# Decoder layers: mixer, cross-attention, feed-forward, convolution and shared-key attention

A Trainium2 kernel in Tile, and a series of changes to it. Each change is traced through the code, then its result is given.

Most activations are kept as feature-by-token tiles of 128 partitions, and each operand of the projections is split into a high and a low part that `mm3` combines in three PE products. Projection weights stream through three `wraw` slots and four `whi` and `wlo` slots; ScalarE makes the high part and VectorE the low part. Products land in eight PSUM banks under the tags `mm`, `sc`, `tr` and `po`, which `ps_tile` takes by name and `mm_tile` and `at_tile` hand out by the rotating lists in `turn`. Between `order_pe()` and `free_pe()` the PE runs in code order, and `tick` fires the `chain` entries that place a norm's sums and rows between the matmuls of other work. The framework derives the semaphores, and a tile gets its slot at its first write, once every reader of the slot's earlier tile is done.

## The kernel

This version passes the check below. Parts that the changes do not touch are left out, as marked.

~~~python
import math
from contextlib import ExitStack
import numpy as np
import concourse.bass as bass
import concourse.tile as tile
from concourse import mybir
from concourse._compat import with_exitstack
F32 = mybir.dt.float32
F32R = mybir.dt.float32r
AF = mybir.ActivationFunctionType
ALU = mybir.AluOpType
P = 128
S = 512
D = 1024
KT = D // P
NT = S // P
DFF = 2816
FT = DFF // P
FH = FT // 2
MEM = 256
NEG = -1.0e30
FLOOR = 1.0e29
NSA_H = 8
BUCKETS = 32
CMP_N = 31
BW = 640
WB = (3, 4)
LAG = 3
XORDER = "Q0 Q1 Q2 P3 Q3 P4 S0 P5 S1 V0 Q4 Q5 P6 S2 V1 Q6 P7 Q7 S3 V2 V3"
WHOLE = slice(0, S)
HALVES = (slice(0, S // 2), slice(S // 2, S))
VECS = [
# ... lines 33 to 44 left out
VW = _o
@with_exitstack
def kernel_body(ctx: ExitStack, tc: tile.TileContext, t: dict, out: bass.AP, stop=None):
    nc = tc.nc
    const = ctx.enter_context(tc.tile_pool(name="const", bufs=1))
    act_p = ctx.enter_context(tc.tile_pool(name="act_p", bufs=1))
    wp = ctx.enter_context(tc.tile_pool(name="wp", bufs=3))
    dramp = ctx.enter_context(tc.tile_pool(name="dramp", bufs=1, space=bass.MemoryType.DRAM))
    uid = [0]
    def nm(s):
        uid[0] += 1
        return f"{s}_{uid[0]}"
    psum = ctx.enter_context(tc.tile_pool(name="psum", bufs=1, space=bass.MemoryType.PSUM))
    banks = {"mm": 2, "sc": 3, "tr": 2, "po": 1}
    turn = {"mm": ["mm", "tr", "mm", "tr", "po"], "at": ["sc"]}
    def ps_tile(tag):
        return psum.tile([P, 512], F32, tag=tag, bufs=banks[tag], name=nm(tag))
    def next_tile(kind):
        turn[kind].append(turn[kind].pop(0))
        return ps_tile(turn[kind][-1])
    def mm_tile():
        return next_tile("mm")
    def at_tile():
        return next_tile("at")
    def f32(ap):
        return ap.bitcast(F32)
    nhalf = const.tile([P, 4], F32, name="nhalf")
    nc.gpsimd.memset(nhalf, -0.5)
    nc.scalar.activation(const.tile([P, 4], F32, name="warm0"), nhalf, AF.Copy)
    vec = const.tile([P, VW], F32, name="vec")
    nc.scalar.dma_start(vec, t["vecs"])
    def load_x():
        xa = act_p.tile([P, KT, S], F32, name=nm("x"), tag="x")
        return xa, [xa[:, j] for j in range(KT)]
# ... lines 79 to 81 left out
    for j in range(KT):
        nc.sync.dma_start(x[j], t["xT"][j * P : (j + 1) * P, :])
        if j == KT - 2:
            w_next.append(wp.tile([P, D], F32, tag="wraw", bufs=WB[0], name="w_next"))
            nc.sync.dma_start(w_next[0], t["w_in_f"][1])
        if j == 0:
            w_first = wp.tile([P, D], F32, tag="wraw", bufs=WB[0], name="w_first")
# ... lines 89 to 91 left out
    ident = const.tile([P, P], F32, name="ident")
    nc.sync.dma_start(ident, t["ident"])
    tri = const.tile([P, P], F32, name="tri")
    nc.sync.dma_start(tri, t["tri"])
    t_strict = const.tile([P, P], F32, name="t_strict")
    nc.sync.dma_start(t_strict, t["tri_strict"])
    ones = const.tile([P, P], F32, name="ones")
    nc.vector.memset(ones, 1.0)
    def v(name, j):
        o = VOFF[name] + j
        return vec[:, o : o + 1]
    last_hi = [None]
    def split(src, hi, lo, scale=None, pieces=1, hp=1):
        if scale is None:
            w = src.shape[-1] // hp
            for c in range(hp):
                sl = slice(c * w, (c + 1) * w) if hp > 1 else slice(None)
                last_hi[0] = nc.scalar.activation(hi[:, sl], src[:, sl], AF.Copy)
            w = src.shape[-1] // pieces
            for c in range(pieces):
                sl = slice(c * w, (c + 1) * w) if pieces > 1 else slice(None)
                nc.vector.tensor_tensor(lo[:, sl], src[:, sl], f32(hi[:, sl]), ALU.subtract)
        else:
            nc.scalar.activation(hi, src, AF.Copy, scale=scale)
            nc.vector.scalar_tensor_tensor(lo, src, scale, f32(hi), ALU.mult, ALU.subtract)
    def load_w(ap, width, raw=None, pieces=1, hp=1):
        if raw is None:
            raw = wp.tile([P, width], F32, tag="wraw", bufs=WB[0], name=nm("wraw"))
            nc.sync.dma_start(raw, ap)
        hi = wp.tile([P, width], F32R, tag="whi", bufs=WB[1], name=nm("whi"))
        lo = wp.tile([P, width], F32R, tag="wlo", bufs=WB[1], name=nm("wlo"))
        split(raw, hi, lo, pieces=pieces, hp=hp)
        return hi, lo
    def mm3(ps, lh, ll, rh, rl, start, stop):
        nc.tensor.matmul(ps, lh, rh, start=start, stop=False)
        nc.tensor.matmul(ps, lh, rl, start=False, stop=False)
        nc.tensor.matmul(ps, ll, rh, start=False, stop=stop)
    chain = []
    pe_order = ExitStack()
    def tick():
        if chain:
            chain[0][0] -= 1
            if chain[0][0] == 0:
                chain.pop(0)[1]()
    def order_pe():
        pe_order.enter_context(tc.manual_schedule(engines={mybir.EngineType.PE}))
    def free_pe():
        while chain:
            chain.pop(0)[1]()
        pe_order.close()
    def proj(ps, w, xs, ts=WHOLE):
        projs([(ps, w)], xs, ts)
    def projs(sets, xs, ts):
        for k in range(KT):
            sl = slice(k * P, (k + 1) * P)
            for ps, (hi, lo) in sets:
                mm3(ps[:, ts], hi[:, sl], lo[:, sl], xs[k][0][:, ts], xs[k][1][:, ts], k == 0, k == KT - 1)
                tick()
    def square_acc(src, j, state, ts=WHOLE, apart=False, eng=nc.gpsimd):
        if j == KT - 1 and apart:
            if "last" not in state:
                state["last"] = act_p.tile([P, S], F32, tag="sqlast", name=nm("sqlast"))
            nc.scalar.activation(state["last"][:, ts], src[:, ts], AF.Square)
            return
        sq = act_p.tile([P, S], F32, tag="sq", bufs=2, name=nm("sq"))
        nc.scalar.activation(sq[:, ts], src[:, ts], AF.Square)
        if j == 0:
            state["first"] = sq
        elif j == 1:
            state["acc"] = act_p.tile([P, S], F32, tag="sqacc", name=nm("sqacc"))
            eng.tensor_tensor(state["acc"][:, ts], state["first"][:, ts], sq[:, ts], ALU.add)
        else:
            eng.tensor_tensor(state["acc"][:, ts], state["acc"][:, ts], sq[:, ts], ALU.add)
    def inv_rms(state, eps=1e-6, ts=WHOLE, psum_only=False):
        if not state:
            for j in range(KT):
                square_acc(x[j], j, state, eng=nc.vector)
        sums = rms_sums(state, eps, ts)
        rt, pb = rms_rows(sums, ts)
        if psum_only:
            return rt, pb
        rb = act_p.tile([P, S], F32, tag="rb", bufs=2, name=nm("rb"))[:, : ts.stop - ts.start]
        nc.vector.tensor_copy(rb, pb)
        return rt, rb
    def rms_sums(state, eps, ts):
        n = (ts.stop - ts.start) // P
        pr = at_tile()
        accs = [state[k] for k in ("acc", "last") if k in state]
        for a, acc in enumerate(accs):
            for i in range(n):
                c = ts.start + i * P
                nc.tensor.matmul(pr[:, 4 * a + i : 4 * a + i + 1], acc[:, c : c + P], ones[:, 0:1], start=True, stop=True)
        ms = act_p.tile([P, 4], F32, tag="ms", bufs=2, name=nm("ms"))
        nc.vector.tensor_scalar(ms[:, :n], pr[:, :n], 1.0 / D, eps, ALU.mult, ALU.add)
        if len(accs) == 2:
            nc.vector.scalar_tensor_tensor(ms[:, :n], pr[:, 4 : 4 + n], 1.0 / D, ms[:, :n], ALU.mult, ALU.add)
        rt = act_p.tile([P, 4], F32, tag="rt", bufs=3, name=nm("rt"))
        nc.gpsimd.tensor_tensor(rt[:, :n], ms[:, :n], nhalf[:, :n], ALU.pow)
        return rt
    def rms_rows(rt, ts):
        n = (ts.stop - ts.start) // P
        pb = at_tile()
        for i in range(n):
            nc.tensor.transpose(pb[:, i * P : (i + 1) * P], rt[:, i : i + 1].to_broadcast([P, P]), ident)
        return rt, pb[:, : n * P]
    def split_x(j, gname):
        h = act_p.tile([P, S], F32R, tag=f"xh{j}", name=nm(f"xh{j}"))
        lo = act_p.tile([P, S], F32R, tag=f"xl{j}", name=nm(f"xl{j}"))
        split(x[j], h, lo, v(gname, j))
        return h, lo
    def post_norm_add(y, state, nxt):
        st2, xs = {}, []
        for j in range(KT):
            xs.append([act_p.tile([P, S], F32R, tag=f"x{q}{j}", name=nm(f"x{q}{j}")) for q in "hl"])
        def step(ts):
            sums = []
            def finish():
                _, rb = rms_rows(sums[0], ts)
                with tc.manual_schedule(engines={mybir.EngineType.DVE}):
                    for i in range(KT + LAG):
                        if i < KT:
                            nc.vector.tensor_tensor(y[i][:, ts], y[i][:, ts], rb, ALU.mult)
                            nc.gpsimd.tensor_tensor(x[i][:, ts], x[i][:, ts], y[i][:, ts], ALU.add)
                        if i >= LAG:
                            j = i - LAG
                            split(x[j][:, ts], xs[j][0][:, ts], xs[j][1][:, ts], v(nxt, j))
            chain.append([5, lambda: sums.append(rms_sums(state, 1e-6, ts))])
            chain.append([5, finish])
        return xs, st2, step
    def ffn(fp, xs, st, wg, wu, wd, out_cb, head=0, tail=0, step=None):
        r = []
        def up(p, pg, pu):
            if not r:
                r.append(inv_rms(st)[1])
            rb = r[0]
            gr = fp.tile([P, S], F32, tag="gr", bufs=2, name=nm("gr"))
            nc.vector.tensor_tensor(gr, pg, rb, ALU.mult)
            nc.scalar.activation(gr, gr, AF.Silu)
            su = fp.tile([P, S], F32, tag="su", bufs=2, name=nm("su"))
            nc.vector.tensor_tensor(su, pu, rb, ALU.mult)
            nc.vector.tensor_tensor(su, su, gr, ALU.mult)
            hh = fp.tile([P, S], F32R, tag=f"hh{p}", name=nm("hh"))
            hl = fp.tile([P, S], F32R, tag=f"hl{p}", name=nm("hl"))
            split(su, hh, hl)
            return hh, hl
        def down(half, n, ws, pd, h, ts=WHOLE):
            for k in range(FH):
                hi, lo = ws[k // 6]
                sl = slice(k % 6 * P, (k % 6 + 1) * P)
                mm3(pd[:, ts], hi[:, sl], lo[:, sl], h[k][0][:, ts], h[k][1][:, ts], k == 0, k == FH - 1)
                tick()
        for half in range(2):
            h = []
            nh = 0 if half else head
            ws = [[load_w(w[n], D, pieces=4) for w in (wg, wu)] for n in range(nh)]
            pss = [(mm_tile(), mm_tile()) for n in range(nh)]
            for ts in HALVES:
                for n in range(nh):
                    projs(list(zip(pss[n], ws[n])), xs, ts)
            free_pe()
            for p in range(FH):
                n = half * FH + p
                if p < nh:
                    pg, pu = pss[p]
                else:
                    g = load_w(wg[n], D)
                    u = load_w(wu[n], D)
                    pg = mm_tile()
                    proj(pg, g, xs)
                    pu = at_tile()
                    proj(pu, u, xs)
                h.append(up(p, pg, pu))
            def load_down(n):
                return [load_w(wd[half, n][:, a * P : b * P], (b - a) * P) for a, b in ((0, 6), (6, FH))]
            nt = tail if half else 0
            for n in range(KT - nt):
                pd = mm_tile() if n % 2 else at_tile()
                down(half, n, load_down(n), pd, h)
                out_cb(half, n, pd, WHOLE)
            ws = {n: load_down(n) for n in range(KT - nt, KT)}
            pds = {n: mm_tile() if n % 2 else at_tile() for n in ws}
            if nt:
                order_pe()
            for ts in HALVES:
                for n in ws:
                    down(half, n, ws[n], pds[n], h, ts)
                    out_cb(half, n, pds[n], ts)
                if nt and step:
                    step(ts)
    def linear_out(xs, w, cb, tail=0, step=None):
        for n in range(KT - tail):
            wt = load_w(w[n], D)
            ps = mm_tile() if n % 2 else at_tile()
            proj(ps, wt, xs)
            cb(n, ps, WHOLE)
        ws = {n: load_w(w[n], D) for n in range(KT - tail, KT)}
        pss = {n: mm_tile() if n % 2 else at_tile() for n in ws}
        if tail:
            order_pe()
        for ts in HALVES:
            for n in ws:
                proj(pss[n], ws[n], xs, ts)
                cb(n, pss[n], ts)
            if step:
                step(ts)
    def dump():
        for j in range(KT):
            nc.sync.dma_start(out[j * P : (j + 1) * P, :], x[j])
    def open_pool(name, side, **kw):
        st_ = ExitStack()
        return st_, st_.enter_context(tc.tile_pool(name=name, bufs=1, side=side, **kw))
    raw0 = []
    xs, st = [], {}
    for j in range(KT):
        xs.append(split_x(j, "mix_norm_pre"))
        if j == 0:
            raw0.append(load_w(None, D, w_first, 2, 2))
    yn_s, yn = open_pool("yn", "left")
    ml_s, mp = open_pool("ml", "left")
    na_s, na = open_pool("na", "right")
    cmp_s, cq = open_pool("cq", "right")
    def feat(i):
        w = raw0.pop() if raw0 else load_w(t["w_in_f"][i], D, w_next.pop() if w_next else None, 2, 2)
        ps = mm_tile()
        proj(ps, w, xs)
        return ps
    cmpx = {}
    first = [feat(0), feat(1)]
    wide = load_w(t["w_in_f"][2], D)
    with tc.issue_after(last_hi[0].ins):
        for j in range(KT):
            square_acc(x[j], j, st, apart=True, eng=nc.vector)
    bq = cq
    relb = bq.tile([BUCKETS + 1, NSA_H], F32, name="relb")
    nc.vector.memset(relb[BUCKETS : BUCKETS + 1, :], NEG)
    nc.sync.dma_start(relb[0:BUCKETS, :], t["rel_bias_T"])
    onehot = bq.tile([P, 1024], F32, tag="Xh", name="onehot")[0 : BUCKETS + 1, 0:BW]
    nc.sync.dma_start(onehot, t["onehot"])
    flip = bq.tile([P, 2, 64], F32, tag="hidT", name="flip").rearrange("p a b -> p (a b)")
    nc.sync.dma_start(flip, t["flip"])
    urow = bq.tile([P, 1024], F32, tag="Xl", name="urow")[0:NSA_H, 0:BW]
    for c in range(2):
        pb = at_tile()
        sl = slice(c * 320, (c + 1) * 320)
        nc.tensor.matmul(pb[:NSA_H, :320], relb, onehot[:, sl], start=True, stop=True)
        nc.scalar.activation(urow[:, sl], pb[:NSA_H, :320], AF.Copy)
    uscr = dramp.tile([NSA_H, BW], F32, name="uscr")
    nc.scalar.dma_start(uscr, urow)
    got = []
    order_pe()
    chain.append([3, lambda: got.append(rms_sums(st, 1e-6, WHOLE))])
    chain.append([5, lambda: got.append(rms_rows(got[0], WHOLE)[1])])
    raw0.append(wide)
    third = feat(2)
    raw0.append(load_w(t["w_in_f"][3], D))
    raw4 = feat(3)
    free_pe()
    rt = got[0]
    rb = act_p.tile([P, S], F32, tag="rb", bufs=2, name=nm("rb"))
    nc.vector.tensor_copy(rb, got[1])
    for ps, nme in zip(first, ("kc", "vc")):
        X = cq.tile([P, 2, 544], F32, name=f"X{nme}")
# ... lines 354 to 360 left out
    gsum = mp.tile([P, S], F32, name="gsum")
    nc.vector.tensor_tensor(gsum, ps, rb, ALU.mult)
    gsig = cq.tile([32, S], F32, name="gsig")
    nc.scalar.activation(gsig, gsum[0:32], AF.Sigmoid)
    _, T = load_x()
    def bias_tile(h):
        b = uscr[h : h + 1, 0:1]
        tf = mp.tile([P, 516], F32, tag=f"smo{h % 4}", name=nm("tf"))[:, :S]
        nc.scalar.dma_start(tf, bass.AP(tensor=b.tensor, offset=b.offset, ap=[[1, P], [1, S]]))
        pf = at_tile()
        nc.tensor.matmul(pf, flip, tf, start=True, stop=True)
        nc.scalar.activation(T[h], pf, AF.Copy, scale=-1.0)
    kz = {}
    for bi, br in enumerate(("slc", "win")):
        ps = feat(3 + bi) if bi else raw4
        for kv in range(2):
            z = na.tile([P, S], F32, name=f"kz_{br}{kv}")
# ... lines 378 to 382 left out
    kcz = na.tile([P, P], F32, name="kcz")
    nc.gpsimd.memset(kcz, 0.0)
    vbd = na.tile([P, P], F32, name="vbd")
    nc.gpsimd.memset(vbd, 0.0)
    w2 = cq.tile([P, 2, 2, P], F32, name="w2")
    nc.sync.dma_start(w2, t["cmp_w2"])
    def cmp_hidden(which, nme):
        X = cmpx[nme]
        Xp = cq.tile([P, 16, 2, 32], F32, tag="Xp", name=nm("Xp"))
# ... lines 392 to 397 left out
        Xh = cq.tile([P, 16, 64], F32R, tag="Xh", name=nm("Xh"))
        Xl = cq.tile([P, 16, 64], F32R, tag="Xl", name=nm("Xl"))
# ... lines 400 to 409 left out
    def cmp_out(which, ph):
        hid = cq.tile([64, 256], F32, tag="hid", name=nm("hid"))
# ... lines 412 to 415 left out
        hidT = cq.tile([P, 2, 64], F32, tag="hidT", name=nm("hidT"))
# ... lines 417 to 431 left out
    for p in range(4):
        ps = feat(5 + p)
        q = na.tile([P, S], F32, name=f"qn{p}")
# ... lines 435 to 440 left out
    ig = act_p.tile([P, S], F32, tag="sq", bufs=2, name="ig")[0:4]
    fg = act_p.tile([P, S], F32, tag="sq", bufs=2, name="fg")[0:4]
# ... lines 443 to 445 left out
    ab = act_p.tile([P, S], F32, tag="sqacc", name="ab")[0:4]
# ... lines 447 to 450 left out
    Fc = act_p.tile([P, S], F32, tag="rb", bufs=2, name="Fc")[0:4]
    nc.vector.tensor_tensor_scan(Fc, ones[0:4, 0:1].to_broadcast([4, S]), fg, 0.0, ALU.mult, ALU.add)
    nc.vector.tensor_tensor(ig, ig, Fc, ALU.subtract)
    nM = act_p.tile([P, S], F32, tag="sqlast", name="nM")
# ... lines 455 to 462 left out
    Gt = mp.tile([P, NT, 4], F32, name="Gt")
    emt = mp.tile([P, NT, 4], F32, name="emt")
# ... lines 465 to 467 left out
    gtok = na.tile([P, NT, 24], F32, name="gtok")
# ... lines 469 to 472 left out
    def token_tiles(chunks, wd, xs_, ntok, cb, ws=None):
        per = 1024 // wd
        ws = ws or [load_w(c, 1024) for c in chunks]
        for i in range(ntok):
            ps = mm_tile()
            ts_ = slice(i * P, (i + 1) * P)
            for k in range(KT):
                hi, lo = ws[k // per]
                sl = slice((k % per) * wd, (k % per + 1) * wd)
                mm3(ps[:, :wd], xs_[k][0][:, ts_], xs_[k][1][:, ts_], hi[:, sl], lo[:, sl], k == 0, k == KT - 1)
                tick()
            cb(i, ps[:, :wd])
    vnsa = na.tile([P, NT, 256], F32, name="vnsa")
# ... lines 486 to 492 left out
    Pc = [nw.tile([P, P], F32, name=f"Pc{i}") for i in range(NT)]
    for i in range(NT):
        nc.gpsimd.memset(Pc[i], 0.0)
    def coef(sums, h, br, floor):
        sc = nw.tile([P, NT], F32, tag="coef", bufs=4, name=nm("coef"))
        if floor:
            nc.vector.tensor_scalar(sums, sums, 1e-30, None, ALU.max)
        nc.vector.reciprocal(sc, sums)
        nc.vector.tensor_tensor(sc, sc, gtok[:, :, 3 * h + br], ALU.mult)
        return sc
    def softmax_rows(ps, bias, ptile, sm, masked):
        nmx = nw.tile([P, 1], F32, tag="nmx", bufs=8, name=nm("nmx"))
        nc.vector.tensor_tensor_reduce(masked, ps, bias, 1.0, FLOOR, ALU.add, ALU.min, nmx)
        nc.scalar.activation(ptile, masked, AF.Exp, bias=nmx, scale=-1.0, accum_out=sm)
    def nsa_cmp(p):
        heads = (p, 4 + p)
        cs_ = [nw.tile([P, NT], F32, tag=f"cs{hx}", bufs=2, name=nm("cs")) for hx in range(2)]
        for i in range(NT):
# ... lines 511 to 513 left out
            for hx, h in enumerate(heads):
                c0 = 415 - 128 * i
                msk = nw.tile([P, 32], F32, tag="cmsk", bufs=4, name=nm("cmsk"))
# ... lines 517 to 523 left out
    def nsa_cmp_out(p):
        po = ps_tile("po")
        ptc = ps_tile("tr")
        for i in range(NT):
            nc.tensor.transpose(ptc[:, i * P : (i + 1) * P], Pc[i], ident)
        PcT = nw.tile([P, S], F32, tag="PcT", name=nm("PcT"))
        nc.vector.tensor_copy(PcT, ptc)
        nc.tensor.matmul(po, vbd, PcT, start=True, stop=False)
        return po
    def nsa_scores(p, bi, hx):
        br, h = ("slc", "win")[bi], p + 4 * hx
        sums = nw.tile([P, NT], F32, tag="sums", bufs=4, name=nm("sums"))
        Ps = []
        for i in range(NT):
            L = (i + 1) * P
            sc = ps_tile("sc")
            nc.tensor.matmul(sc[:, :L], qn[p][:, i * P : (i + 1) * P], kz[br, hx][:, :L], start=True, stop=True)
            pt_ = nw.tile([P, L], F32, tag=f"P{i}", bufs=3, name=nm("P"))
# ... lines 542 to 547 left out
    def nsa_transpose(hx, Ps):
        pt = nw.tile([P, 1280], F32, tag=f"PT{hx}", name=nm("PT"))
# ... lines 550 to 562 left out
        return pt
    def nsa_values(po, bi, PT):
        o = 0
        for j in range(NT):
            n = S - j * P
            for hx in range(2):
                c0 = bi * 128 + hx * 64
                nc.tensor.matmul(po[64 * hx : 64 * hx + 64, j * P :], vnsa[:, j, c0 : c0 + 64],
                                 PT[hx][:, o : o + n], start=False, stop=bi == 1 and j == NT - 1)
            o += n
# ... lines 573 to 575 left out
    for u in range(len(units) + 1):
        if u < len(units):
            live[u] = nsa_scores(*units[u])
        if u:
# ... lines 580 to 583 left out
            if hx == 1:
                nsa_values(po, bi, PT)
                if bi == 1:
                    yh = yn.tile([P, S], F32R, name=f"ynh{p}")
                    yl = yn.tile([P, S], F32R, name=f"ynl{p}")
# ... lines 589 to 593 left out
    for c in range(4):
        ps = feat(9 + c)
        u = mp.tile([P, 516], F32, tag="smo3", name=nm("cu"))[:, : 3 + S]
        nc.gpsimd.memset(u[:, 0:3], 0.0)
        nc.vector.tensor_tensor(u[:, 3:], ps, rb, ALU.mult)
        a = mp.tile([P, 516], F32, tag=f"smo{c % 2}", name=nm("ca"))[:, :S]
# ... lines 600 to 603 left out
        if c < 2:
            zs = []
            for hf in range(2):
                z = mp.tile([P, S], F32, name=f"qm{c}{hf}")
# ... lines 608 to 612 left out
        else:
            z = mp.tile([P, S], F32, name=f"km{c}")
            nc.scalar.activation(z, a, AF.Silu, bias=v("conv_b", c))
            qkm.append(z)
    vml = mp.tile([P, NT, 4, 130], F32, name="vml")
    nc.gpsimd.memset(vml[:, :, :, 128:130], 1.0)
    for g in range(2):
        token_tiles([t["w_in_mv"][g, c] for c in range(2)], 256, xs, NT,
                    lambda i, ps, g=g: nc.scalar.activation(
                        vml[:, i, 2 * g : 2 * g + 2, 0:128], ps.rearrange("p (h d) -> p h d", h=2), AF.Copy,
                        scale=rt[:, i : i + 1]))
    smo = []
    for h in range(4):
        ps = feat(13 + h)
        z = mp.tile([P, 516], F32, tag=f"smo{h}", name=nm("smo"))[:, :S]
# ... lines 628 to 632 left out
    kmem = [kvm.tile([P, MEM], F32, name=f"kmem{n}") for n in range(KT)]
    vmem = [kvm.tile([P, D], F32, name=f"vmem{i}") for i in range(2)]
    mm_s, mq = open_pool("mq", "right")
    mst, ms_ = {}, []
    for c in range(2):
        mraw = wp.tile([P, 4, MEM], F32, tag="wraw", bufs=WB[0], name=nm("memT"))
        nc.sync.dma_start(mraw, t["memT"][c].rearrange("p (k s) -> p k s", k=4))
        for k in range(4):
            j = 4 * c + k
            if j % 2 == 0:
                h2 = act_p.tile([P, 2, MEM], F32R, tag=f"xh{j // 2}", name=nm("memh"))
                l2 = act_p.tile([P, 2, MEM], F32R, tag=f"xl{j // 2}", name=nm("meml"))
            h, lo = h2[:, j % 2], l2[:, j % 2]
            split(mraw[:, k], h, lo, v("mem_norm", j))
            square_acc(mraw[:, k], j, mst, slice(0, MEM))
            ms_.append((h, lo))
    mrt, mrb = inv_rms(mst, ts=slice(0, MEM))
    lp_s, lp = open_pool("lp", "left")
    selh = lp.tile([P, 4, P], F32, name="selh")
    nc.gpsimd.memset(selh, 0.0)
    nc.scalar.dma_start(selh[0:4], t["selh"])
    for hp in range(2):
        As = {}
        for h in (2 * hp, 2 * hp + 1):
            pb = ps_tile("tr")
            nc.tensor.matmul(pb, selh[:, h], nM, start=True, stop=True)
            Mb = lp.tile([P, NT, P], F32, tag="Mb", name=nm("Mb"))
            pbv = pb.rearrange("p (i c) -> p i c", i=4)
            nc.vector.tensor_tensor(Mb, pbv, tri.unsqueeze(1).to_broadcast([P, NT, P]), ALU.add)
            for j in range(NT):
                n = S - j * P
                sc = ps_tile("sc")
                nc.tensor.matmul(sc[:, :n], qkm[2 + hp][:, j * P : (j + 1) * P], qkm[hp][h % 2][:, j * P :],
                                 start=True, stop=True)
                W = lp.tile([P, n], F32, tag=f"Wm{h % 2}{j}", name=nm("Wm"))
                nc.scalar.activation(W[:, 0:P], Mb[:, j], AF.Exp, bias=Gt[:, j, h : h + 1])
                if n > P:
                    nc.scalar.activation(W[:, P:], pb[:, (j + 1) * P :], AF.Exp, bias=Gt[:, j, h : h + 1])
                nc.vector.scalar_tensor_tensor(W, sc[:, :n], 0.125, W, ALU.mult, ALU.mult)
                As[h, j] = W
        yt = lp.tile([P, NT, 2, P], F32, tag="yt", name=nm("yt"))
        for i in range(NT):
            pn = ps_tile("sc").rearrange("p (h d) -> p h d", h=2)
            for hx in range(2):
                h = 2 * hp + hx
# ... lines 678 to 680 left out
            dn = lp.tile([P, 2], F32, tag="dn", bufs=4, name=nm("dn"))
            sq_ = lp.tile([P, 2], F32, tag="sqs", bufs=4, name=nm("sqs"))
            nsq = lp.tile([P, P], F32, tag="nsq", bufs=2, name=nm("nsq"))
# ... lines 684 to 692 left out
        for hx in range(2):
            h = 2 * hp + hx
            nc.scalar.activation(smo[h], smo[h], AF.Sigmoid)
            tr = ps_tile("tr")
            for i in range(NT):
                nc.tensor.transpose(tr[:, i * P : (i + 1) * P], yt[:, i, hx], ident)
            nc.vector.tensor_tensor(smo[h], smo[h], tr, ALU.mult)
            yh = act_p.tile([P, S], F32R, tag=f"xh{4 + h}", name=nm("yh"))
            yl = act_p.tile([P, S], F32R, tag=f"xl{4 + h}", name=nm("yl"))
            split(smo[h], yh, yl, v("mlstm_norm", h))
            ymix.append((yh, yl))
    lp_s.close()
    ml_s.close()
    def mem_keys(n):
        w = load_w(t["w_xk"][n], D)
        ps = mm_tile()
        proj(ps, w, ms_, slice(0, MEM))
        nc.vector.tensor_tensor(kmem[n], ps[:, :MEM], mrb, ALU.mult)
    def mem_values(g, ws=None):
        token_tiles([t["w_xv"][g, c] for c in range(2)], 256, ms_, 2,
                    lambda i, ps: nc.scalar.activation(vmem[i][:, g * 256 : (g + 1) * 256], ps, AF.Copy,
                                                       scale=mrt[:, i : i + 1]), ws)
    for n in range(KT):
        mem_keys(n)
    for g in range(4):
        mem_values(g)
    xa, x = load_x()
    for j in range(KT):
        nc.sync.dma_start(x[j], t["xT"][j * P : (j + 1) * P, :])
    yp_s, yp = open_pool("yp", "left")
    y = [yp.tile([P, S], F32, name=f"y{j}") for j in range(KT)]
    yst = {}
    def y_cb(gname):
        def cb(n, ps, ts):
            square_acc(ps, n, yst, ts, True)
            nc.scalar.activation(y[n][:, ts], ps[:, ts], AF.Copy, scale=v(gname, n))
        return cb
    xs, st, norm = None, None, None
    def mix_step(ts):
        nonlocal xs, st, norm
        if norm is None:
            xs, st, norm = post_norm_add(y, yst, "xattn_norm_pre")
        norm(ts)
    linear_out(ymix, t["w_out"], y_cb("mix_norm_post"), 3, mix_step)
    yp_s.close()
    yn_s.close()
    mm_s.close()
    turn.update(mm=["mm", "tr"], at=["sc", "sc", "sc", "po"])
    if stop == "mix":
        dump()
        kv_s.close()
        return
    xp_s, xp = open_pool("xp", "left")
    qp_s, qp = open_pool("qp", "right")
    oh = []
    def x_proj(n):
        if n < head:
            ps = pss[n]
        else:
            wt = load_w(t["w_xq"][n], D)
            ps = mm_tile() if n % 2 else at_tile()
            proj(ps, wt, xs)
        return ps
    def x_query(n, ps):
        d = n % 2
        qf = qp.tile([P, S], F32, tag="qf", bufs=2, name=nm("qf"))
        nc.vector.scalar_tensor_tensor(qf, ps, 1.0 / 16.0, rb, ALU.mult, ALU.mult)
        h = qp.tile([P, S], F32R, tag=f"qxh{d}", bufs=2, name=nm("qxh"))
        lo = qp.tile([P, S], F32R, tag=f"qxl{d}", bufs=2, name=nm("qxl"))
        split(qf, h, lo)
        qx[n] = (h, lo)
    def x_scores(hd):
        km2, prs = [], []
        for d in range(2):
            h = qp.tile([P, MEM], F32R, tag=f"kh{d}", bufs=2, name=nm("kh"))
            lo = qp.tile([P, MEM], F32R, tag=f"kl{d}", bufs=2, name=nm("kl"))
            split(kmem[2 * hd + d], h, lo)
            km2.append((h, lo))
        for i in range(NT):
            sc = mm_tile()
            for d in range(2):
                q_, k_ = qx[2 * hd + d], km2[d]
                sl = slice(i * P, (i + 1) * P)
                mm3(sc[:, :MEM], q_[0][:, sl], q_[1][:, sl], k_[0], k_[1], d == 0, d == 1)
            st_ = qp.tile([P, 4], F32, tag="xst", bufs=8, name=nm("xst"))
            nc.vector.tensor_reduce(st_[:, 0:1], sc[:, :MEM], mybir.AxisListType.X, ALU.max, negate=True)
            pr = qp.tile([P, MEM], F32, tag="xpr", bufs=8, name=nm("xpr"))
            nc.scalar.activation(pr, sc[:, :MEM], AF.Exp, bias=st_[:, 0:1], accum_out=st_[:, 1:2])
            nc.vector.reciprocal(st_[:, 2:3], st_[:, 1:2])
            nc.gpsimd.tensor_scalar(pr, pr, st_[:, 2:3], 1.0, ALU.mult, ALU.mult)
            prs.append(pr)
        return prs
    def x_values(hd, prs):
        vs_ = []
        for m in range(2):
            h = qp.tile([P, 256], F32R, tag=f"vh{m}", name=nm("vh"))
            lo = qp.tile([P, 256], F32R, tag=f"vl{m}", name=nm("vl"))
            split(vmem[m][:, hd * 256 : hd * 256 + 256], h, lo)
            vs_.append((h, lo))
        pT = []
        for m in range(2):
            tr = at_tile()
            for i in range(NT):
                nc.tensor.transpose(tr[:, i * P : (i + 1) * P], prs[i][:, m * P : (m + 1) * P], ident)
            h = qp.tile([P, S], F32R, tag=f"pTh{m}", name=nm("pTh"))
            lo = qp.tile([P, S], F32R, tag=f"pTl{m}", name=nm("pTl"))
            split(tr, h, lo)
            pT.append((h, lo))
        for d in range(2):
            f = 2 * hd + d
            ps = mm_tile()
            for m in range(2):
                vh, vl = vs_[m]
                mm3(ps, vh[:, d * P : d * P + P], vl[:, d * P : d * P + P], pT[m][0], pT[m][1], m == 0, m == 1)
            h = xp.tile([P, S], F32R, name=f"oh{f}")
            lo = xp.tile([P, S], F32R, name=f"ol{f}")
            split(ps, h, lo)
            oh.append((h, lo))
    qx = {}
    head = 3
    ws = [load_w(t["w_xq"][n], D, pieces=4) for n in range(head)]
    pss = [mm_tile() for n in range(head)]
    for ts in HALVES:
        projs(list(zip(pss, ws)), xs, ts)
    free_pe()
    _, rb = inv_rms(st)
    prs = {}
    for step in XORDER.split():
        k, n = step[0], int(step[1:])
        if k == "P":
            pss[n:] = [x_proj(n)]
        elif k == "Q":
            x_query(n, pss[n])
        elif k == "S":
            prs[n] = x_scores(n)
# ... lines 828 to 831 left out
    y = [yp.tile([P, S], F32, name=f"yx{j}") for j in range(KT)]
    yst = {}
    xs, st, step = post_norm_add(y, yst, "ffn_norm_pre")
    linear_out(oh, t["w_xo"], y_cb("xattn_norm_post"), 3, step)
    xp_s.close()
    yp_s.close()
# ... lines 838 to 842 left out
    fp = fs.enter_context(tc.tile_pool(name="fp", bufs=1))
    y = [fp.tile([P, S], F32, name=f"yf{j}") for j in range(KT)]
    yst = {}
    def ff_cb(half, n, ps, ts):
        if half == 0:
            nc.scalar.activation(y[n], ps, AF.Copy)
        else:
            nc.vector.tensor_tensor(y[n][:, ts], y[n][:, ts], ps[:, ts], ALU.add)
            square_acc(y[n], n, yst, ts, True)
            nc.scalar.activation(y[n][:, ts], y[n][:, ts], AF.Copy, scale=v("ffn_norm_post", n))
    xs2, st2, step = post_norm_add(y, yst, "ffn1_norm_0")
    ffn(fp, xs, st, t["wg0"], t["wu0"], t["wd0"], ff_cb, 2, 2, step)
    xs, st = xs2, st2
    fs.close()
    if stop == "ffn":
# ... lines 858 to 860 left out
    def half_ffn(xs, st, idx, nxt, head=0, tail=0, step=None, ap=False):
        st2, xs2 = {}, []
        def cb(half, n, ps, ts):
            last_add[0] = nc.vector.scalar_tensor_tensor(x[n][:, ts], ps[:, ts], 0.5, x[n][:, ts], ALU.mult, ALU.add)
            if half == 1:
                if nxt is not None:
                    xs2.append(split_x(n, nxt))
                square_acc(x[n], n, st2, ts, ap)
        with tc.tile_pool(name=f"fp{idx}", bufs=1) as fp:
            ffn(fp, xs, st, t[f"wg{idx}"], t[f"wu{idx}"], t[f"wd{idx}"], cb, head, tail,
                step and (lambda ts: step(st2, ts)))
        return xs2, st2
    xs, st = half_ffn(xs, st, 1, "mix_norm_0", head=2)
    if stop == "f1":
        dump()
        return
    rt, rb = inv_rms(st)
    cs = ExitStack()
    cp = cs.enter_context(tc.tile_pool(name="cp", bufs=1))
    conv = []
    macc = cp.tile([P, S], F32, name="macc")
    lst = {}
    dmask = cp.tile([P, 32], F32, name="dmask")
    nc.scalar.dma_start(dmask, t["dmask"])
    wtap = cp.tile([P, KT * 32], F32, name="wtap")
    nc.scalar.dma_start(wtap, t["w_tap"])
    G = 5
    def gate(j, pg, pa, gl, ts):
        gt = cp.tile([P, S], F32, tag="gt", bufs=2, name=nm("gt"))[:, ts]
        nc.vector.tensor_tensor(gt, pg[:, ts], rb[:, ts], ALU.mult)
        nc.scalar.activation(gt, gt, AF.Sigmoid, bias=v("b_pw1", KT + j))
        g = gl[:, 30 + ts.start : 30 + ts.stop]
        nc.vector.tensor_tensor(g, pa[:, ts], rb[:, ts], ALU.mult)
        nc.vector.scalar_tensor_tensor(g, g, v("b_pw1", j), gt, ALU.add, ALU.mult)
    def replicate(gl, R, ts):
        c0 = ts.start + 4 * G - 4 if ts.start else 0
        w = ts.stop + 4 * G - 4 - c0
        scr = dramp.tile([P, S + 4 * G], F32, tag="glscr", bufs=2, name=nm("glscr"))
        nc.sync.dma_start(scr[:, : w + 4], gl[:, c0 : c0 + w + 4])
        for r in range(4):
            a = scr[0:1, r : r + 1]
            nc.sync.dma_start(R[32 * r : 32 * r + 32, :, c0 : c0 + w],
                              bass.AP(tensor=a.tensor, offset=a.offset, ap=[[S + 4 * G, 32], [32 * (S + 4 * G), 4], [1, w]]))
    def glu_tiles(j):
        sets = [(at_tile(), load_w(t["w_pw1"][KT + j], D)), (mm_tile(), load_w(t["w_pw1"][j], D))]
        gl = cp.tile([P, 544], F32, tag="gl", bufs=3, name=nm("gl"))
        nc.gpsimd.memset(gl[:, 0:30], 0.0)
        R = cp.tile([P, 4, S + 4 * G - 4], F32, tag="R", bufs=2, name=nm("R"))
        wbd = cp.tile([P, 4 * G, 32], F32, tag="wbd", bufs=2, name=nm("wbd"))
        nc.gpsimd.tensor_tensor(wbd, dmask.unsqueeze(1).to_broadcast([P, 4 * G, 32]),
                                wtap[:, 32 * j : 32 * j + 4 * G].unsqueeze(2).to_broadcast([P, 4 * G, 32]), ALU.mult)
        conv.append(cp.tile([P, S], F32, name=f"conv{j}"))
        return sets, gl, R, wbd
    def glu(j, sets, gl, R, wbd, ts=WHOLE):
        if ts == WHOLE:
            for ps, w in sets:
                proj(ps, w, xs)
        else:
            projs(sets, xs, ts)
        gate(j, sets[0][0], sets[1][0], gl, ts)
        replicate(gl, R, ts)
    def depthwise(j, sets, gl, R, wbd, ts=WHOLE):
        pc = at_tile()
        for g in range(G):
            for cg in range(4):
# ... lines 926 to 929 left out
        c2 = cp.tile([P, S], F32, tag="c2", bufs=2, name=nm("c2"))[:, ts]
# ... lines 931 to 944 left out
    def ln_sums(ts):
# ... lines 946 to 953 left out
        lm = cp.tile([P, 8], F32, tag="lm", bufs=2, name=nm("lm"))[:, : 2 * n]
        nc.vector.tensor_scalar(lm, pr[:, 0 : 2 * n], 1.0 / D, None, ALU.mult)
        nc.vector.scalar_tensor_tensor(lm, pr[:, 2 * n : 4 * n], 1.0 / D, lm, ALU.mult, ALU.add)
        m2 = cp.tile([P, 4], F32, tag="m2", bufs=2, name=nm("m2"))[:, :n]
# ... lines 958 to 960 left out
    def ln_mean(n, lm, m2, ts):
# ... lines 962 to 964 left out
        mu = cp.tile([P, S], F32, tag="mu", name=nm("mu"))[:, : n * P]
# ... lines 966 to 974 left out
    def ln_finish(n, lm, m2, ts):
        pb = at_tile()
        for i in range(n):
            nc.tensor.transpose(pb[:, i * P : (i + 1) * P], m2[:, i : i + 1].to_broadcast([P, P]), ident)
        for j in range(KT):
            c = conv[j][:, ts]
            last = nc.vector.tensor_tensor(c, c, pb[:, : n * P], ALU.mult)
            nc.scalar.activation(c, c, AF.Silu, bias=v("ln_b", j), scale=v("ln_g", j))
            split(c, ys[j][0][:, ts], ys[j][1][:, ts])
        return last
# ... lines 985 to 998 left out
    nc.scalar.activation(cp.tile([P, 1], F32, name="warm"), ident[:, 0:1], AF.Silu)
    depthwise(j, *tl, ts=HALVES[0])
    ys = [[act_p.tile([P, S], F32R, tag=f"x{q}{j}", name=nm(f"c{q}{j}")) for q in "hl"] for j in range(KT)]
# ... lines 1002 to 1006 left out
    def pw2_cb(n, ps, ts):
        nc.vector.scalar_tensor_tensor(x[n], ps, v("b_pw2", n), x[n], ALU.add, ALU.add)
        xs2.append(split_x(n, "ffn2_norm_0"))
        square_acc(x[n], n, st2)
# ... lines 1011 to 1039 left out
    kp = kvs.enter_context(tc.tile_pool(name="kp", bufs=1))
    rt, rb = inv_rms(st)
    ksh = []
    for n in range(KT):
# ... lines 1044 to 1046 left out
        k_ = kp.tile([P, S], F32, tag=f"ksh{n}", name=f"ksh{n}")
        nc.vector.tensor_tensor(k_, ps, rb, ALU.mult)
        ksh.append(k_)
    vsh = kp.tile([P, NT, D], F32, name="vsh")
# ... lines 1051 to 1062 left out
    sp = ss.enter_context(tc.tile_pool(name="sp", bufs=1))
    at_out = []
    def stick_proj(ps, w, half):
        hi, lo = w
        for k in range(4 * half, 4 * half + 4):
            sl = slice(k * P, (k + 1) * P)
            mm3(ps, hi[:, sl], lo[:, sl], xs[k][0], xs[k][1], k == 0, k == KT - 1)
    def stick_scores(n, hx, ps):
        qz = sp.tile([P, S], F32, tag=f"qz{hx}", bufs=2, name=nm("qz"))
# ... lines 1072 to 1075 left out
        for i in range(NT):
            L = (i + 1) * P
            sc = mm_tile()
            nc.tensor.matmul(sc[:, :L], qz[:, i * P : (i + 1) * P], ksh[n][:, :L], start=True, stop=True)
            be = sp.tile([P, L], F32, tag=f"be{i}", bufs=2, name=nm("be"))
            ob = sp.tile([P, S + 1], F32, tag="ob", bufs=3, name=nm("ob"))
            rm = sp.tile([P, S], F32, tag="rm", bufs=3, name=nm("rm"))
            dg = sp.tile([P, P], F32, tag="dg", bufs=3, name=nm("dg"))
# ... lines 1084 to 1096 left out
    def stick_transpose(hx, Ws):
        pt = sp.tile([P, 1280], F32, tag=f"PT{hx}", bufs=1, name=nm("PT"))
# ... lines 1099 to 1112 left out
    def stick_values(n, PTs):
# ... lines 1114 to 1122 left out
        h = kp.tile([P, S], F32R, tag=f"ksh{n}", name=f"sh{n}")
        lo = sp.tile([P, S], F32R, name=f"sl{n}")
# ... lines 1125 to 1148 left out
    def wo_cb(n, ps, ts):
        nc.vector.tensor_tensor(x[n], x[n], ps, ALU.add)
        xs2.append(split_x(n, "ffn2_norm_1"))
        square_acc(x[n], n, st2)
# ... lines 1153 to 1159 left out
    def final(st, ts):
# ... lines 1161 to 1166 left out
        with tc.issue_after(last_add[0].ins):
            for ts, rb in zip(HALVES, rows):
                rs = act_p.tile([P, S], F32, tag="rb", bufs=2, name=nm("rs"))
# ... lines 1170 to 1181 left out
def _tile_cols(w):
    K, N = w.shape
    return np.ascontiguousarray(w.reshape(K // P, P, N // P, P).transpose(2, 1, 0, 3)).reshape(N // P, P, K)
def _tile_rows(w, per):
    K, N = w.shape
    return np.ascontiguousarray(w.reshape(K // (P * per), per, P, N).transpose(0, 2, 1, 3)).reshape(-1, P, per * N)
def _quarters(w):
    return np.stack([_tile_rows(w[:, g : g + 256], 4) for g in range(0, w.shape[1], 256)])
def _tile_down(w):
    a = w.reshape(2, FH, P, KT, P).transpose(0, 3, 2, 1, 4)
    return np.ascontiguousarray(a).reshape(2, KT, P, FH * P)
def _bucket(d):
    n = np.maximum(d, 0)
    nf = np.maximum(n, 1).astype(np.float32)
    big = 16 + (np.log(nf / np.float32(16)) / np.float32(math.log(8.0)) * np.float32(16)).astype(np.int32)
    return np.where(n < 16, n, np.minimum(big, BUCKETS - 1))
# ... lines 1198 to 1254 left out
    def col(a):
        return a.reshape(-1, P).T
# ... lines 1257 to 1277 left out
def kernel(**inputs):
    import concourse.bacc as _bacc
    from concourse.bass_utils import run_bass_kernel_spmd as _run
    arrays = _layout({k: np.asarray(a) for k, a in inputs.items()})
    nc = _bacc.Bacc("TRN2", target_bir_lowering=False, num_devices=1)
    t = {k: nc.dram_tensor(k, a.shape, mybir.dt.from_np(a.dtype), kind="ExternalInput").ap() for k, a in arrays.items()}
    out = nc.dram_tensor("outT", (D, S), F32, kind="ExternalOutput").ap()
    with tile.TileContext(nc, schedule_with_timeline_sim=True) as tc:
        kernel_body(tc, t, out)
    r = _run(nc, [arrays], core_ids=[0])
    return np.ascontiguousarray(np.asarray(r.results[0]["outT"]).T)[None]
~~~

## The check

Each version is built for the chip and then run in the instruction-level simulator with its race detector on. The run must end, and the outputs must be finite and agree with the reference within bounds. A version can fail by a data race (a PSUM bank conflict among them), a semaphore race, a deadlock, NaN or inf, wrong values, a read of memory that it has not written, or a refusal by the build. The simulator fills memory that was never written with NaN and refuses most reads of bytes that still belong to an earlier tile. Tile gives a tile its slot at its first write; tiles of one tag take their slots in the order in which the code first writes them, while other ready work may be reordered; a deadlock over slots is found when the kernel is built.

## Change 1, to the kernel above

~~~diff
--- before.py
+++ after.py
@@ -173,6 +173,19 @@
         rb = act_p.tile([P, S], F32, tag="rb", bufs=2, name=nm("rb"))[:, : ts.stop - ts.start]
         nc.vector.tensor_copy(rb, pb)
         return rt, rb
+    def inv_rms_chain(state, first, second):
+        if not state:
+            for j in range(KT):
+                square_acc(x[j], j, state, eng=nc.vector)
+        got = []
+        def finish():
+            rt, pb = rms_rows(got[0], WHOLE)
+            rb = act_p.tile([P, S], F32, tag="rb", bufs=2, name=nm("rb"))
+            nc.vector.tensor_copy(rb, pb)
+            got[:] = [rt, rb]
+        chain.append([first, lambda: got.append(rms_sums(state, 1e-6, WHOLE))])
+        chain.append([second, finish])
+        return got
     def rms_sums(state, eps, ts):
         n = (ts.stop - ts.start) // P
         pr = at_tile()
@@ -208,12 +221,12 @@
             def finish():
                 _, rb = rms_rows(sums[0], ts)
                 with tc.manual_schedule(engines={mybir.EngineType.DVE}):
-                    for i in range(KT + LAG):
+                    for i in range(KT + 3):
                         if i < KT:
                             nc.vector.tensor_tensor(y[i][:, ts], y[i][:, ts], rb, ALU.mult)
                             nc.gpsimd.tensor_tensor(x[i][:, ts], x[i][:, ts], y[i][:, ts], ALU.add)
-                        if i >= LAG:
-                            j = i - LAG
+                        if i >= 3:
+                            j = i - 3
                             split(x[j][:, ts], xs[j][0][:, ts], xs[j][1][:, ts], v(nxt, j))
             chain.append([5, lambda: sums.append(rms_sums(state, 1e-6, ts))])
             chain.append([5, finish])
@@ -249,9 +262,17 @@
                 for n in range(nh):
                     projs(list(zip(pss[n], ws[n])), xs, ts)
             free_pe()
+            if nh:
+                order_pe()
+                got = inv_rms_chain(st, 4, 6)
+                pss.append(tuple(at_tile() for _ in range(2)))
+                for ps, w in zip(pss[nh], (wg, wu)):
+                    proj(ps, load_w(w[nh], D), xs)
+                free_pe()
+                r.append(got[1])
             for p in range(FH):
                 n = half * FH + p
-                if p < nh:
+                if p < len(pss):
                     pg, pu = pss[p]
                 else:
                     g = load_w(wg[n], D)
@@ -733,7 +754,7 @@
         if norm is None:
             xs, st, norm = post_norm_add(y, yst, "xattn_norm_pre")
         norm(ts)
-    linear_out(ymix, t["w_out"], y_cb("mix_norm_post"), 3, mix_step)
+    linear_out(ymix, t["w_out"], y_cb("mix_norm_post"), 2, mix_step)
     yp_s.close()
     yn_s.close()
     mm_s.close()
~~~

The change adds `inv_rms_chain`, which queues the norm sums and rows between the matmuls of an extra projected pair in `ffn`, replaces `LAG` by 3, and gives the `w_out` projection a tail of 2. Two things are to be checked: whether the `at_tile` slots of the extra pair and of the chained norm can all be granted in the fixed PE order, and whether `got[1]` holds `rb` when `r` takes it.

The two head pairs of `ffn` come from `mm_tile`; with `mm=["mm", "tr"]` their four tiles fill both `mm` and both `tr` banks until `up` reads them. `pss.append(tuple(at_tile() for _ in range(2)))`, the queued `rms_sums` and the queued `rms_rows` take four consecutive entries of `at=["sc", "sc", "sc", "po"]`. From any position these are three `sc` and one `po`, exactly what `banks` offers. The earlier norm has fired before them, and its tiles are read by vector work that needs nothing from the extra pair. No PE instruction waits for a bank that a later one must free.

`inv_rms_chain` queues counts 4 and 6, and the two `proj` calls tick 16 times. At tick 4 `got` becomes `[rt]`; at tick 10 `finish` reads `got[0]` and sets `got[:] = [rt, rb]`. Both precede `r.append(got[1])`, so `up` receives `rb`.

`LAG` is already 3, and a tail of 2 gives 16 ticks, above the 10 that one half's norm needs.

Verdict: it passes the check.

Result: the version passed the check.

## Change 2, to the kernel above

~~~diff
--- before.py
+++ after.py
@@ -714,7 +714,7 @@
                                                        scale=mrt[:, i : i + 1]), ws)
     for n in range(KT):
         mem_keys(n)
-    for g in range(4):
+    for g in range(2):
         mem_values(g)
     xa, x = load_x()
     for j in range(KT):
@@ -733,7 +733,8 @@
         if norm is None:
             xs, st, norm = post_norm_add(y, yst, "xattn_norm_pre")
         norm(ts)
-    linear_out(ymix, t["w_out"], y_cb("mix_norm_post"), 3, mix_step)
+        mem_values(2 if ts == HALVES[0] else 3)
+    linear_out(ymix, t["w_out"], y_cb("mix_norm_post"), 2, mix_step)
     yp_s.close()
     yn_s.close()
     mm_s.close()
@@ -745,12 +746,16 @@
     xp_s, xp = open_pool("xp", "left")
     qp_s, qp = open_pool("qp", "right")
     oh = []
+    pv = ["mm", "mm", "po"]
+    def pv_tile():
+        pv.append(pv.pop(0))
+        return ps_tile(pv[-1])
     def x_proj(n):
         if n < head:
             ps = pss[n]
         else:
             wt = load_w(t["w_xq"][n], D)
-            ps = mm_tile() if n % 2 else at_tile()
+            ps = pv_tile()
             proj(ps, wt, xs)
         return ps
     def x_query(n, ps):
@@ -769,7 +774,7 @@
             split(kmem[2 * hd + d], h, lo)
             km2.append((h, lo))
         for i in range(NT):
-            sc = mm_tile()
+            sc = ps_tile("sc")
             for d in range(2):
                 q_, k_ = qx[2 * hd + d], km2[d]
                 sl = slice(i * P, (i + 1) * P)
@@ -791,7 +796,7 @@
             vs_.append((h, lo))
         pT = []
         for m in range(2):
-            tr = at_tile()
+            tr = ps_tile("tr")
             for i in range(NT):
                 nc.tensor.transpose(tr[:, i * P : (i + 1) * P], prs[i][:, m * P : (m + 1) * P], ident)
             h = qp.tile([P, S], F32R, tag=f"pTh{m}", name=nm("pTh"))
@@ -800,7 +805,7 @@
             pT.append((h, lo))
         for d in range(2):
             f = 2 * hd + d
-            ps = mm_tile()
+            ps = pv_tile()
             for m in range(2):
                 vh, vl = vs_[m]
                 mm3(ps, vh[:, d * P : d * P + P], vl[:, d * P : d * P + P], pT[m][0], pT[m][1], m == 0, m == 1)
~~~

The change moves two `mem_values` groups into `mix_step`, shortens the tail to 2, and gives the cross-attention tiles fixed PSUM tags and a `pv_tile` rotation. Two things are to be checked: whether `whi`, `wlo` and the `ms_` slots allow both groups to run between the tail halves, and whether each `sc`, `tr`, `mm` or `po` tile is released without waiting on a later tile of its tag.

A tail of 2 holds two of the four `whi` and `wlo` slots, and the two chunks of `mem_values(2)` take the others. Its matmuls precede the second half in PE order and free them for `mem_values(3)`. Of the two tail tiles only output 7 comes from `mm_tile`, so the token tiles find a bank. The `ms_` tiles keep `xh0` to `xh3` and `xl0` to `xl3` until group 3 ends, so the first-half splits of `post_norm_add` wait. The PE work up to there reads `ymix`, weights, `ms_` and norm sums, none of which needs those splits, and the chunk splits stand outside the vector `manual_schedule` block. The waiting rows tile keeps one `sc` bank; the second half's sums and rows use the other two.

Each `sc` tile of `x_scores` is read by its own reduce and exponential, each `tr` tile by its own `split`. `pv` goes mm, mm, po. P4 holds one `mm` bank until Q4 while both V0 tiles pass through the other. P5, P6 and P7 take `po` in turn, and Q5, Q6 and Q7 read each before its next owner.

Verdict: it passes the check.

Result: the version passed the check.

## Change 3, to the kernel above

~~~diff
--- before.py
+++ after.py
@@ -714,7 +714,7 @@
                                                        scale=mrt[:, i : i + 1]), ws)
     for n in range(KT):
         mem_keys(n)
-    for g in range(4):
+    for g in range(3):
         mem_values(g)
     xa, x = load_x()
     for j in range(KT):
~~~

The change shortens the loop over `mem_values` from four groups to three. Two things are to be checked: whether every column of `vmem` that `x_values` reads for `hd` 0 to 3 is still written, and whether the earlier release of the `ms_` tiles keeps the later `xh` and `xl` tiles ordered after their last readers.

`vmem` holds two tiles of 1024 columns, and the activation in `mem_values` writes columns `g * 256 : (g + 1) * 256` of each. With `range(3)` the values 0, 1 and 2 of `g` cover columns 0 to 767. `XORDER` ends with V3, and `x_values` reads `vmem[m][:, hd * 256 : hd * 256 + 256]`, which for `hd` 3 is columns 768 to 1023. The shortened loop has put no values there when the `split` for `m` 0 copies them with its ScalarE activation.

The release place is sound. The `ms_` tiles hold tags `xh0` to `xh3` and `xl0` to `xl3`, and the tiles of `post_norm_add` get those slots only after the last matmul that reads them, now one of group 2.

The V3 read of `vmem[0]` is therefore a read of memory that this tile has not written; the simulator refuses it where the bytes still belong to an earlier tile. A chip would carry whatever those SBUF bytes hold through `vh` and `vl` into the two output tiles of head 3, so its values would be wrong too.

Verdict: it reads memory that it has not written, or goes out of bounds.

Result: the version read memory that it had not written, or went out of bounds.

~~~text
RuntimeError: Attempt to read data for sbuf tensor vmem0_2625 (id: 481) accessed memory that's potentially conflicting with
  - qn3_688 (line 434, id: 118)
  - gtok_778 (line 468, id: 136)
~~~

## Change 4, to the kernel above

~~~diff
--- before.py
+++ after.py
@@ -244,7 +244,7 @@
             h = []
             nh = 0 if half else head
             ws = [[load_w(w[n], D, pieces=4) for w in (wg, wu)] for n in range(nh)]
-            pss = [(mm_tile(), mm_tile()) for n in range(nh)]
+            pss = [(mm_tile(), at_tile()) for n in range(nh)]
             for ts in HALVES:
                 for n in range(nh):
                     projs(list(zip(pss[n], ws[n])), xs, ts)
@@ -714,7 +714,7 @@
                                                        scale=mrt[:, i : i + 1]), ws)
     for n in range(KT):
         mem_keys(n)
-    for g in range(4):
+    for g in range(2):
         mem_values(g)
     xa, x = load_x()
     for j in range(KT):
@@ -733,7 +733,8 @@
         if norm is None:
             xs, st, norm = post_norm_add(y, yst, "xattn_norm_pre")
         norm(ts)
-    linear_out(ymix, t["w_out"], y_cb("mix_norm_post"), 3, mix_step)
+        mem_values(2 if ts == HALVES[0] else 3)
+    linear_out(ymix, t["w_out"], y_cb("mix_norm_post"), 2, mix_step)
     yp_s.close()
     yn_s.close()
     mm_s.close()
@@ -811,7 +812,7 @@
     qx = {}
     head = 3
     ws = [load_w(t["w_xq"][n], D, pieces=4) for n in range(head)]
-    pss = [mm_tile() for n in range(head)]
+    pss = [mm_tile() if n % 2 else at_tile() for n in range(head)]
     for ts in HALVES:
         projs(list(zip(pss, ws)), xs, ts)
     free_pe()
~~~

The change moves two `mem_values` groups into `mix_step` with a tail of 2, and takes some head tiles of the cross-attention queries and of `ffn` from `at_tile`. Two things are to be checked: whether `whi` and `wlo` hold the tail weights and the `token_tiles` chunks together, and whether the `at` rotation gives `inv_rms` in `ffn` no bank that an unread head tile holds.

The tail of 2 holds two of the four `whi` and `wlo` slots, and the two chunks of one `mem_values` group fill the rest; group 2 ends before the second half and group 3 follows it in PE order. The 16 ticks of each group exceed the 10 that a half's norm needs, so the chain is empty at `turn.update`.

From there `at` entries 1 and 2 are `sc` for head tiles 0 and 2, and `inv_rms` takes 3 (`sc`) and 4 (`po`). P4, P6 and four `x_values` calls add ten, `w_xo` with its first-half norm six. The `ffn` heads get 21 and 22 (`sc`), the queued norm 23 (`sc`) and 24 (`po`), and `inv_rms` 25 and 26, both through the third `sc` bank.

That call uses 36 entries, so the head of idx 1 starts at the same position. Where nothing is queued, two head tiles and `inv_rms` make one full turn of three `sc` and one `po`, one bank each.

Verdict: it passes the check.

Result: the version passed the check.

## Change 5, to the kernel above

~~~diff
--- before.py
+++ after.py
@@ -244,7 +244,7 @@
             h = []
             nh = 0 if half else head
             ws = [[load_w(w[n], D, pieces=4) for w in (wg, wu)] for n in range(nh)]
-            pss = [(mm_tile(), mm_tile()) for n in range(nh)]
+            pss = [(mm_tile(), at_tile()) for n in range(nh)]
             for ts in HALVES:
                 for n in range(nh):
                     projs(list(zip(pss[n], ws[n])), xs, ts)
@@ -714,7 +714,7 @@
                                                        scale=mrt[:, i : i + 1]), ws)
     for n in range(KT):
         mem_keys(n)
-    for g in range(4):
+    for g in range(3):
         mem_values(g)
     xa, x = load_x()
     for j in range(KT):
@@ -733,6 +733,8 @@
         if norm is None:
             xs, st, norm = post_norm_add(y, yst, "xattn_norm_pre")
         norm(ts)
+        if ts == HALVES[0]:
+            mem_values(3)
     linear_out(ymix, t["w_out"], y_cb("mix_norm_post"), 3, mix_step)
     yp_s.close()
     yn_s.close()
~~~

The change moves `mem_values(3)` into `mix_step` after the first half and takes the second tile of each `ffn` head pair from `at_tile`. Two things are to be checked: whether `inv_rms` in `ffn` can get its `at` tiles while the head pairs are unread, and whether `whi` and `wlo` have slots for the three tail weights and both `token_tiles` chunks at once.

The second-half norm of `w_out` fires in the cross-attention head projections and takes `at` entries 1 and 2 after `turn.update`; `inv_rms` takes 3 and 4. P4, P6 and the `x_values` tiles add ten, `w_xo` with its first-half norm six. The `ffn` pairs would hold 21 and 22, both `sc`, the queued norm 23 (`sc`) and 24 (`po`), and `inv_rms` would pass 25 and 26 through the third `sc` bank. The rotation is no obstacle.

`whi` and `wlo` have four slots each. `linear_out` preloads three tail weights that its second half still reads, and `mix_step` calls `mem_values(3)` between the halves. There `token_tiles` loads two chunks: the first fills slot four, the second has none.

PE is in code order after `order_pe()`. The matmul at k = 4 of token tile 0 reads the second chunk, whose slot must come from a tail weight or from the first chunk. A tail weight is released by its second-half matmuls, the first chunk by those of token tile 1, and both stand behind the waiting matmul. The circle is closed, and the build finds a deadlock.

Verdict: it deadlocks.

Result: the version deadlocked.

~~~text
DeadlockException: Deadlock detected!
Tile kh_943_4559 (needed by I-4561, InstActivation from kernel.py::109) is waiting for a slot of tag 'kh0' of pool 'qp' (bufs=2); all of that tag's slots are held by kh_885_4317, kh_905_4408.
Tile kh_945_4563 (needed by I-4565, InstActivation from kernel.py::109) is waiting for a slot of tag 'kh1' of pool 'qp' (bufs=2); all of that tag's slots are held by kh_887_4321, kh_907_4412.
Tile vh_959_4619 (needed by I-4621, InstActivation from kernel.py::109) is waiting for a slot of tag 'vh0' of pool 'qp' (bufs=1); all of that tag's slots are held by vh_921_4468.
Tile vh_961_4623 (needed by I-4625, InstActivation from kernel.py::109) is waiting for a slot of tag 'vh1' of pool 'qp' (bufs=1); all of that tag's slots are held by vh_923_4472.
[cut]
~~~

## Change 6, on top of change 4

~~~diff
--- before.py
+++ after.py
@@ -244,7 +244,7 @@
             h = []
             nh = 0 if half else head
             ws = [[load_w(w[n], D, pieces=4) for w in (wg, wu)] for n in range(nh)]
-            pss = [(mm_tile(), at_tile()) for n in range(nh)]
+            pss = [(mm_tile(), mm_tile()) for n in range(nh)]
             for ts in HALVES:
                 for n in range(nh):
                     projs(list(zip(pss[n], ws[n])), xs, ts)
@@ -812,7 +812,7 @@
     qx = {}
     head = 3
     ws = [load_w(t["w_xq"][n], D, pieces=4) for n in range(head)]
-    pss = [mm_tile() if n % 2 else at_tile() for n in range(head)]
+    pss = [mm_tile() for n in range(head)]
     for ts in HALVES:
         projs(list(zip(pss, ws)), xs, ts)
     free_pe()
~~~

The change returns the head tiles of `ffn` and of the cross-attention queries to `mm_tile`, keeping the two `mem_values` groups inside `mix_step`. Two things are to be checked: whether the `mm` and `tr` banks can hold every head tile until `rb` is ready without blocking the chained norm, and whether the resulting `at` rotation leaves `inv_rms` a free bank in each place.

The cross-attention head takes three tiles from `mm=["mm", "tr"]`, two of one tag and one of the other, and each tag has two banks. Group 3 of `mem_values` ticks 16 times after the second half queued counts 5 and 5, so that norm has already run and nothing is queued among these projections. In `ffn` four consecutive `mm_tile` calls give two `mm` and two `tr`. The norm queued by `w_xo` uses `at` tiles only, so the held heads cannot block it.

The `at` list starts at `turn.update` with no head tile on it. `inv_rms` takes entries 1 and 2, both `sc`; Q0, Q1 and Q2 then read the heads before P3 asks for a bank. P4, P6 and the `x_values` tiles bring the count to 12, `w_xo` and its first-half norm to 18.

In `ffn` the queued norm gets 19 (`sc`) and 20 (`po`), `inv_rms` 21 and 22 (`sc`). Each is read by vector work that needs no head tile, so a bank always comes free.

Verdict: it passes the check.

Result: the version passed the check.

## Change 7, to the kernel above

~~~diff
--- before.py
+++ after.py
@@ -733,7 +733,7 @@
         if norm is None:
             xs, st, norm = post_norm_add(y, yst, "xattn_norm_pre")
         norm(ts)
-    linear_out(ymix, t["w_out"], y_cb("mix_norm_post"), 3, mix_step)
+    linear_out(ymix, t["w_out"], y_cb("mix_norm_post"), 2, mix_step)
     yp_s.close()
     yn_s.close()
     mm_s.close()
~~~

The change shortens the tail of the `w_out` projection in `linear_out` from 3 output tiles to 2. Two things are to be checked: whether the matmul groups of the second half give `tick` enough counts to fire both `chain` entries of the first half in order, and whether the `pss` tiles and those of `rms_sums` and `rms_rows` fit the `sc` banks in PE order.

The second half runs two `proj` calls of `KT` = 8 steps, which makes 16 ticks. `tick` counts down only `chain[0]`, so the first entry fires at tick 5, inside output 6, and `finish` at tick 10, inside output 7. `finish` reads `sums[0]`, which the first entry appended. Every first-half square stands before them in the code. Sixteen ticks cover the ten needed, and the order is kept.

Output 6 takes its tile from `at_tile`, output 7 from `mm_tile`. Before `turn.update` the `at` list is `["sc"]`, so output 6, the sums tile and the rows tile occupy exactly the three `sc` banks. The tiles of outputs 0, 2 and 4 were read by their own `cb` activations.

The rows tile's vector loop waits for `xl4` to `xl7`, which `ymix` occupies until the tail's second half. Those remaining matmuls write tiles that already have banks, so they complete and release the slots. The second half's norm then draws from banks that the sums tile and output 6 have left.

Verdict: it passes the check.

Result: the version passed the check.

## Change 8, to the kernel above

~~~diff
--- before.py
+++ after.py
@@ -244,7 +244,7 @@
             h = []
             nh = 0 if half else head
             ws = [[load_w(w[n], D, pieces=4) for w in (wg, wu)] for n in range(nh)]
-            pss = [(mm_tile(), mm_tile()) for n in range(nh)]
+            pss = [(mm_tile(), at_tile()) for n in range(nh)]
             for ts in HALVES:
                 for n in range(nh):
                     projs(list(zip(pss[n], ws[n])), xs, ts)
@@ -811,7 +811,7 @@
     qx = {}
     head = 3
     ws = [load_w(t["w_xq"][n], D, pieces=4) for n in range(head)]
-    pss = [mm_tile() for n in range(head)]
+    pss = [mm_tile() if n % 2 else at_tile() for n in range(head)]
     for ts in HALVES:
         projs(list(zip(pss, ws)), xs, ts)
     free_pe()
~~~

The change takes the second tile of each `ffn` head pair, and the even head tiles of the cross-attention queries, from `at_tile`. Two things are to be checked: whether the chained norm finds `sc` and `po` banks while the cross-attention head tiles are held, and whether the `at` rotation reaches `ffn` at a position where no tile of `inv_rms` needs a bank held by an unread head tile.

After `turn.update` head tiles 0 and 2 hold `at` entries 1 and 2, both `sc`. The queued sums take 3 in the last `sc` bank, the queued rows 4 in `po`, and `inv_rms` passes 5 and 6 through the `sc` bank that the sums left. The cross-attention place holds.

P4, P6 and two tiles in each of four `x_values` calls bring the count to 16; `w_xo` adds four outputs and its first-half norm two, making 22. In `ffn` the second tile of pair 0 is then entry 23, `sc`, and that of pair 1 is entry 24, `po`. The queued norm takes 25 and 26, both `sc`. `inv_rms`, called in `up` for p = 0, takes 27 (`sc`) for its sums and 28 (`po`) for its rows.

`banks` gives `po` one slot. Pair 1's tile leaves it only when `up` for p = 1 multiplies it by `rb`; `rb` is the copy of the rows tile; the rows tile waits for `po`. The circle closes and the build deadlocks.

Verdict: it deadlocks.

Result: the version deadlocked.

~~~text
DeadlockException: Deadlock detected!
Tile po_1132_5649 (needed by I-5650, InstMatmult from kernel.py::195) is waiting for a slot of tag 'po' of pool 'psum' (bufs=1); all of that tag's slots are held by po_1115_5374.
Tile mm_1172_5832 (needed by I-5833, InstMatmult from kernel.py::126) is waiting for a slot of tag 'mm' of pool 'psum' (bufs=2); all of that tag's slots are held by mm_1112_5371, mm_1148_5688.
Tile sc_1173_5857 (needed by I-5858, InstMatmult from kernel.py::126) is waiting for a slot of tag 'sc' of pool 'psum' (bufs=3); all of that tag's slots are held by sc_1113_5372, sc_1149_5713, sc_1161_5785.
Tile tr_1184_5904 (needed by I-5905, InstMatmult from kernel.py::126) is waiting for a slot of tag 'tr' of pool 'psum' (bufs=2); all of that tag's slots are held by tr_1114_5373, tr_1160_5760.
[cut]
~~~

## Change 9, on top of change 1

~~~diff
--- before.py
+++ after.py
@@ -735,7 +735,7 @@
                                                        scale=mrt[:, i : i + 1]), ws)
     for n in range(KT):
         mem_keys(n)
-    for g in range(4):
+    for g in range(2):
         mem_values(g)
     xa, x = load_x()
     for j in range(KT):
@@ -754,6 +754,7 @@
         if norm is None:
             xs, st, norm = post_norm_add(y, yst, "xattn_norm_pre")
         norm(ts)
+        mem_values(2 if ts == HALVES[0] else 3)
     linear_out(ymix, t["w_out"], y_cb("mix_norm_post"), 2, mix_step)
     yp_s.close()
     yn_s.close()
@@ -832,7 +833,7 @@
     qx = {}
     head = 3
     ws = [load_w(t["w_xq"][n], D, pieces=4) for n in range(head)]
-    pss = [mm_tile() for n in range(head)]
+    pss = [mm_tile() if n % 2 else at_tile() for n in range(head)]
     for ts in HALVES:
         projs(list(zip(pss, ws)), xs, ts)
     free_pe()
~~~

The change moves two `mem_values` groups into `mix_step` and takes the even head tiles of the cross-attention queries from `at_tile`. Two things are to be checked: whether the `ms_` tiles, `mrt` and the weight slots stay valid until the last moved group without blocking the norm's tiles, and whether `inv_rms` and the extra pair in `ffn` can get their `at` banks at the shifted rotation.

The `ms_` tiles keep `xh0` to `xh3` and `xl0` to `xl3` until group 3 has run, so the first-half splits of `post_norm_add` wait for those slots. The PE work before that reads `ymix`, weights, `ms_` and norm sums, not those splits. Tag `rt` has three slots, enough for `mrt` and the two halves' `rt`. Two tail weights and two chunks fill the four `whi` and `wlo` slots. Of three `sc` banks the waiting rows tile keeps one, leaving two for the second half's norm.

Each group ticks 16 times, so no norm is queued at `turn.update`. Head tiles 0 and 2 take `at` entries 1 and 2 (`sc`), `inv_rms` 3 (`sc`) and 4 (`po`). The `XORDER` steps and `w_xo` bring the count to 20.

In `ffn` the queued norm uses 21 and 22, which vector reads release. The extra pair, sums and rows take 23 to 26: one full turn, three `sc` and one `po`, each with its own bank. That count is the same at any position.

Verdict: it passes the check.

Result: the version passed the check.

## Change 10, to the kernel above

~~~diff
--- before.py
+++ after.py
@@ -811,7 +811,7 @@
     qx = {}
     head = 3
     ws = [load_w(t["w_xq"][n], D, pieces=4) for n in range(head)]
-    pss = [mm_tile() for n in range(head)]
+    pss = [mm_tile() if n % 2 else at_tile() for n in range(head)]
     for ts in HALVES:
         projs(list(zip(pss, ws)), xs, ts)
     free_pe()
~~~

The change takes the even head tiles of the cross-attention queries from `at_tile` in place of `mm_tile`. Two things are to be checked: whether the chained norm and `inv_rms` can get `sc` and `po` banks while the head tiles wait for `rb`, and whether the shifted `at` and `mm` rotations leave the later steps of `XORDER` and `ffn` banks that can be released.

Head tiles 0 and 2 take `at` entries 1 and 2, two of the three `sc` banks, until Q0 and Q2 multiply them by `rb`. The queued sums use entry 3 in the third `sc` bank, which one vector read chain releases, and the queued rows use entry 4, `po`. `inv_rms` takes 5 and 6, both `sc`, one after the other in that third bank. It needs no bank of an unread head tile.

P4 takes entry 7 (`sc`) and holds it to Q4 while V0 uses 8 (`po`) and 9 (`sc`). P6 takes 10 (`sc`) and holds it to Q6 while V1 uses 11 (`sc`) and 12 (`po`). The head takes one `mm` tile; P5 later holds an `mm` bank to Q5 while the S1 and V0 tiles use the other bank and `tr`.

`ffn` starts after 22 entries, with its four head tiles on two `mm` and two `tr` banks. Its queued norm gets 23 (`sc`) and 24 (`po`), `inv_rms` 25 and 26 (`sc`), none held by a head.

Verdict: it passes the check.

Result: the version passed the check.
